# A change to a kernel

A Trainium2 kernel in Tile. Each change is traced through the code before it is run; then its result is given, and at the end why.

## The inputs

From the reference program:

~~~python
D_MODEL = 1024
BATCH = 1
SEQ = 1024
DEPTH = 1
FFN_HIDDEN = 2816
FFN_RESIDUAL_WEIGHT = 0.5
MLA_HEADS = 8
MLA_NOPE_DIM = 64
MLA_ROPE_DIM = 32
MLA_V_DIM = 64
Q_LORA_RANK = 192
KV_LORA_RANK = 128
ROPE_THETA = 10000.0
MAX_POS_OFFSET = 1024
FOX_HEADS = 8
FOX_HEAD_DIM = 64
FOX_WIDTH = FOX_HEADS * FOX_HEAD_DIM
FOX_BF_MIN = 1.0
FOX_BF_MAX = 6.0
MLA_WIDTH = MLA_HEADS * MLA_V_DIM
Q_BLOCK = 128
RMS_EPS = 1e-6
IN_SPLIT_SIZES = (Q_LORA_RANK, KV_LORA_RANK, MLA_ROPE_DIM,
                  FOX_WIDTH, FOX_WIDTH, FOX_WIDTH, FOX_HEADS,
                  D_MODEL, D_MODEL)
IN_WIDTH = sum(IN_SPLIT_SIZES)
kernel_name = "hybrid_mla_fox_macaron_gated"
_drawn_inputs = setup_inputs
def setup_inputs(seed: int = 0) -> dict:
    key = jax.random.key(seed)
    ks = iter(jax.random.split(key, 40))
    f32 = jnp.float32
    def w(shape, fan_in):
        return jax.random.normal(next(ks), (DEPTH,) + shape, f32) * (fan_in ** -0.5)
    def gain(*shape):
        return 1.0 + 0.02 * jax.random.normal(next(ks), (DEPTH,) + shape, f32)
    x = jax.random.normal(next(ks), (BATCH, SEQ, D_MODEL), f32)
    offsets = jax.random.randint(next(ks), (BATCH, 1), 0, MAX_POS_OFFSET, dtype=jnp.int32)
    positions = (offsets + jnp.arange(SEQ, dtype=jnp.int32)[None, :]).astype(jnp.int32)
    return {
        "x": x,
        "positions": positions,
        "ffn1_norm": gain(D_MODEL),
        "ffn1_w_gate": w((D_MODEL, FFN_HIDDEN), D_MODEL),
        "ffn1_w_up": w((D_MODEL, FFN_HIDDEN), D_MODEL),
        "ffn1_w_down": w((FFN_HIDDEN, D_MODEL), FFN_HIDDEN),
        "mix_norm": gain(D_MODEL),
        "w_in": w((D_MODEL, IN_WIDTH), D_MODEL),
        "mla_q_lat_norm": gain(Q_LORA_RANK),
        "mla_w_qb": w((Q_LORA_RANK, MLA_HEADS * (MLA_NOPE_DIM + MLA_ROPE_DIM)), Q_LORA_RANK),
        "mla_kv_lat_norm": gain(KV_LORA_RANK),
        "mla_w_kvb": w((KV_LORA_RANK, MLA_HEADS * (MLA_NOPE_DIM + MLA_V_DIM)), KV_LORA_RANK),
        "mla_q_nope_gain": gain(MLA_NOPE_DIM),
        "mla_q_rope_gain": gain(MLA_ROPE_DIM),
        "mla_k_nope_gain": gain(MLA_NOPE_DIM),
        "mla_k_rope_gain": gain(MLA_ROPE_DIM),
        "fox_q_gain": gain(FOX_HEAD_DIM),
        "fox_k_gain": gain(FOX_HEAD_DIM),
        "fox_b_f": jax.random.uniform(next(ks), (DEPTH, FOX_HEADS), f32, FOX_BF_MIN, FOX_BF_MAX),
        "w_branch_mla": w((MLA_WIDTH, D_MODEL), MLA_WIDTH),
        "w_branch_fox": w((FOX_WIDTH, D_MODEL), FOX_WIDTH),
        "b_gate": 0.02 * jax.random.normal(next(ks), (DEPTH, 2, D_MODEL), f32),
        "w_o": w((D_MODEL, D_MODEL), D_MODEL),
        "ffn2_norm": gain(D_MODEL),
        "ffn2_w_gate": w((D_MODEL, FFN_HIDDEN), D_MODEL),
        "ffn2_w_up": w((D_MODEL, FFN_HIDDEN), D_MODEL),
        "ffn2_w_down": w((FFN_HIDDEN, D_MODEL), FFN_HIDDEN),
    }
def setup_inputs(seed=0):
    import zlib
    import numpy as np
    out = dict(_drawn_inputs(seed))
    spreads = {}
    factors = {'ffn1_norm': 6.41,
     'mix_norm': 8.0,
     'mla_q_lat_norm': 8.0,
     'mla_kv_lat_norm': 8.0,
     'mla_q_nope_gain': 8.0,
     'mla_q_rope_gain': 8.0,
     'mla_k_nope_gain': 8.0,
     'mla_k_rope_gain': 8.0,
     'fox_q_gain': 8.0,
     'fox_k_gain': 8.0,
     'b_gate': 35.22,
     'ffn2_norm': 7.414}
    for name, (base, spread) in spreads.items():
        noise = np.random.default_rng([zlib.crc32(name.encode()), seed]).standard_normal(out[name].shape)
        drawn = base * np.exp(spread * noise) if base else spread * noise
        out[name] = __import__('jax').numpy.asarray(drawn.astype(out[name].dtype))
    for name, factor in factors.items():
        out[name] = (out[name] * factor).astype(out[name].dtype)
    return out
~~~

## The kernel

This version passes the check below. Parts that the changes do not touch are left out, as marked.

~~~python
from contextlib import contextmanager
import numpy as np
import concourse.bass as bass
import concourse.tile as tile
from concourse import mybir
from concourse.masks import make_causal_mask, make_identity, make_upper_triangular
F32 = mybir.dt.float32
F32R = mybir.dt.float32r
BF16 = mybir.dt.bfloat16
I32 = mybir.dt.int32
AF = mybir.ActivationFunctionType
ALU = mybir.AluOpType
AX = mybir.AxisListType
P = 128
T = 1024
NT = T // P
D = 1024
KD = D // P
HID = 2816
NH = HID // P
HEADS = 8
HD = 64
RD = 32
RH = RD // 2
QLAT = 192
KVLAT = 128
LATW = QLAT + KVLAT + RD + HEADS
QHD = HD + RD
EPS = 1e-6
MASK = -3.0e38
HALF = 512
C_FQ = QLAT + KVLAT + RD
C_FK = C_FQ + HEADS * HD
C_FV = C_FK + HEADS * HD
C_FL = C_FV + HEADS * HD
C_GM = C_FL + HEADS
C_GF = C_GM + D
class Layer:
    def __init__(self, tc, ins, out):
        self.tc = tc
        self.nc = tc.nc
        self.i = ins
        self.out = out
        self.bcount = 0
    def psa(self, name="psa"):
        return self.ps.tile([P, 1024], F32, tag="a", bufs=2, name=name)
    def psb(self, name="psb"):
        return self.ps.tile([P, 512], F32, tag="b", bufs=3, name=name)
    def psg(self, name="psg"):
        return self.ps.tile([P, 512], F32, tag="g", bufs=1, name=name)
    def psbg(self):
        self.bcount = (self.bcount + 1) % 4
        return self.psg() if self.bcount == 3 else self.psb()
    def slot(self, tag, dt=F32):
        bufs = {"u": 4, "v": 2, "act": 2, "wd": 2}[tag]
        return self.big.tile([P, 4096], dt, tag=tag, bufs=bufs, name="s_" + tag)
    def rsqrt(self, ss, inv_n):
        nc = self.nc
        n = ss.shape[1]
        a = self.sm.tile([P, 24], F32, tag="rs_a", bufs=2, name="rs_a")[:, :n]
        y = self.sm.tile([P, 24], F32, tag="rs_y", bufs=2, name="rs_y")[:, :n]
        t = self.sm.tile([P, 24], F32, tag="rs_t", bufs=2, name="rs_t")[:, :n]
# ... lines 63 to 69 left out
    def rsqrt1(self, ss, inv_n):
        nc = self.nc
        a, y, t, r = (self.sm.tile([P, 1], F32, tag="r1" + c, bufs=3, name="r1" + c) for c in "aytr")
        v = nc.vector
        v.tensor_scalar(out=a, in0=ss, scalar1=-0.5 * inv_n, scalar2=-0.5 * EPS, op0=ALU.mult, op1=ALU.add)
        nc.scalar.activation(y, ss, AF.Abs_reciprocal_sqrt, bias=self.eps, scale=inv_n)
        v.tensor_scalar(out=t, in0=y, scalar1=y, scalar2=a, op0=ALU.mult, op1=ALU.mult)
        v.tensor_scalar(out=r, in0=t, scalar1=1.5, scalar2=y, op0=ALU.add, op1=ALU.mult)
        return r
    @contextmanager
    def in_order(self, *engines):
# ... lines 81 to 86 left out
        for i in traced[start:]:
# ... lines 88 to 90 left out
            if e in prev:
                self.tc.add_manual_dep(
# ... lines 93 to 97 left out
    def follow(self, name):
        self.tc.add_manual_dep(
            self.nc.cur_bb.bb.instructions[-1], name,
            mybir.DependencyInfo(mybir.DependencyClass.NoSync, mybir.DependencyReason.DATA),
            reason="follow",
        )
    def mm3(self, out, lh, ll, rh, rl, start, stop):
        mm = self.nc.tensor.matmul
        mm(out, lhsT=lh, rhs=rh, start=start, stop=False)
        mm(out, lhsT=lh, rhs=rl, start=False, stop=False)
        mm(out, lhsT=ll, rhs=rh, start=False, stop=stop)
    def split_sb(self, hi, lo, src):
        self.nc.scalar.copy(hi, src)
        self.nc.vector.tensor_tensor(out=lo, in0=src, in1=hi, op=ALU.subtract)
    def run(self):
        tc = self.tc
        with tc.tile_pool(name="cst", bufs=1) as self.cst, \
                tc.tile_pool(name="sm", bufs=2) as self.sm, \
                tc.tile_pool(name="big", bufs=1) as self.big, \
                tc.tile_pool(name="ring", bufs=1) as self.ring, \
                tc.tile_pool(name="dram", bufs=1, space=bass.MemoryType.DRAM) as self.dram, \
                tc.tile_pool(name="ps", bufs=1, space=bass.MemoryType.PSUM) as self.ps:
            self.layer()
    def layer(self):
# ... lines 122 to 125 left out
        gc = self.ring.tile([KD, P], F32, tag="y", bufs=2, name="gc")
# ... lines 127 to 135 left out
        def tail(t):
            if t < 0:
                mix["g"] = self.gain("mix_norm")
                lat["w"] = self.in_weights("lat", None)
                return
            self.norm_tile(mix, t)
            if t >= 2:
                self.lat_tile(lat["w"], mix, t - 2)
# ... lines 144 to 155 left out
        ws.append(self.wo_weights(1, "v"))
        norm2 = self.norm_begin(x, self.gain("ffn2_norm"), ("act", "wd"), junk_y=True)
        first = [self.col_split(l) for l in self.ffn_loads("ffn2", 0)]
        for n in range(2):
# ... lines 160 to 166 left out
        def tail2(t):
            if t >= 0:
                cut = (0, HALF, D) if t == NT - 1 else (0, D)
                for e, f in zip(cut, cut[1:]):
                    self.nc.sync.dma_start(self.out[0][t * P:(t + 1) * P, e:f], x[t // 4][:, t % 4, e:f])
        self.ffn(x, norm2, "ffn2", "v", "u", first, tail2)
    def start(self, norm, loads, gc):
        ET = mybir.EngineType
        nc = self.nc
        diag = self.ring.tile([P, NT, P], F32, tag="atp", bufs=2, name="diag")
        ready = lambda t: self.norm_parts(norm, t, diag[:, t, :] if "vvvvvvvv"[t] == "d" else None, "vvvvvvvv"[t])
        self.g1 = self.cst.tile([P, KD, 1], F32, name="g1")
        with self.in_order(ET.Activation, ET.DVE, ET.PE):
            warm = self.psg("warm")
            for k in range(20):
                nc.tensor.transpose(warm[:, (k % 4) * P:(k % 4 + 1) * P], self.ident, self.ident)
            (s0, t0, c0), (s1, t1, c1), (s2, t2, c2), (s3, t3, c3) = (ready(t) for t in range(4))
            def gain():
                pc = self.psb("pgain")
                nc.tensor.transpose(pc[:, :KD], gc, self.ident[:KD, :KD])
                nc.vector.tensor_copy(self.g1[:, :, 0], pc[:, :KD])
            box = []
            pg, pu = self.psbg(), self.psbg()
            pair = slice(0, 256)
            a, b = (lambda o=o, k=k: self.high(o, box[k], norm["hi"][0], pair) for k, o in enumerate((pg, pu)))
            def w():
                for k in range(4):
                    nc.tensor.transpose(warm[:, (k % 4) * P:(k % 4 + 1) * P], self.ident, self.ident)
            w0 = lambda: box.append(self.col_split(loads[0], gain=self.g1, eng=nc.gpsimd, low=None))
            w1 = lambda: box.append(self.col_split(loads[1], gain=self.g1, eng=nc.gpsimd, low=None))
            for f in (s0, gain, t0, s1, t1, s2, c0, t2, s3, c1, w0, a, w1, t3, b, c2, c3):
                f()
            return self.first_half(norm, box, [ready(t) for t in range(4, NT)], (pg, pu))
    def first_half(self, norm, first, parts, begun=None):
# ... lines 201 to 203 left out
        hi, lo = hT[0][0], hT[1][0]
        cols = slice(256 if begun else 0, HALF)
        a, b = (lambda o=o, w=w: self.high(o, w, hi, cols) for o, w in ((pg, first[0]), (pu, first[1])))
        (ca, cb), (da, db) = (self.low(o, w, hi, lo) for o, w in ((pg, first[0]), (pu, first[1])))
# ... lines 208 to 216 left out
        return first, (pg, pu)
    def high(self, o, w, hi, cols=slice(0, HALF)):
        for k in range(KD):
            self.nc.tensor.matmul(
                o[:, cols], lhsT=w[0][:, k, :], rhs=hi[:, k, cols], start=k == 0 and cols.start == 0, stop=False
            )
    def low(self, o, w, hi, lo):
        def first():
            for k in range(KD):
                self.nc.tensor.matmul(o, lhsT=w[1][:, k, :], rhs=hi[:, k, :], start=False, stop=False)
        def second():
            for k in range(KD):
                self.nc.tensor.matmul(o, lhsT=w[0][:, k, :], rhs=lo[:, k, :], start=False, stop=k == KD - 1)
        return first, second
    def constants(self):
        nc = self.nc
        c = self.cst
        self.ident = c.tile([P, P], F32, name="ident")
        make_identity(nc, self.ident)
        self.eps = c.tile([P, 1], F32, name="eps")
        nc.gpsimd.memset(self.eps, EPS)
        warm = self.sm.tile([P, 1], F32, tag="ss", bufs=4, name="warm")
        nc.scalar.activation(warm, self.eps, AF.Abs_reciprocal_sqrt)
        d = self.dram
        self.xd = d.tile([T, D], F32, name="xd")
        self.latd = d.tile([NT, P, LATW], F32, name="latd")
        self.ad = d.tile([HEADS, 4, T], F32, name="ad")
        self.bd = d.tile([HEADS, 4, T], F32, name="bd")
        self.gd = d.tile([2, KD, P, T], F32, name="gd")
        self.fd = d.tile([2, 2, 4, P, T], F32, name="fd")
        self.mn = d.tile([2, 2, HEADS, HD, T], F32, name="mn")
        self.mr = d.tile([2, HEADS, RD, T], F32, name="mr")
        self.mk = d.tile([2, RD, T], F32, name="mk")
        self.vd = d.tile([2, NT, P, HEADS * P], F32, name="vd")
        self.rd = d.tile([2, 4, 2, T], F32, name="rd")
        self.atd = d.tile([2, 4, P, T], F32, name="atd")
    def constants2(self):
        nc = self.nc
        c = self.cst
        i = self.i
        self.maskb = c.tile([P, P], BF16, name="maskb")
        make_causal_mask(nc, self.maskb, mask_val=MASK)
        cols = c.tile([P, 8], F32, name="cols")
        self.halfpi, self.gq, self.gk, self.gqm, self.gkm = (cols[:, k:k + 1] for k in range(5))
        nc.gpsimd.memset(cols, 1.0)
        nc.gpsimd.memset(self.halfpi, float(np.float32(np.pi / 2)))
        for j in range(2):
            nc.sync.dma_start(self.gq[j * HD:(j + 1) * HD, :], i["fox_q_gain"].rearrange("a d -> d a"))
            nc.sync.dma_start(self.gk[j * HD:(j + 1) * HD, :], i["fox_k_gain"].rearrange("a d -> d a"))
            nc.sync.dma_start(self.gqm[j * HD:(j + 1) * HD, :], i["mla_q_nope_gain"].rearrange("a d -> d a"))
            nc.sync.dma_start(self.gkm[j * HD:(j + 1) * HD, :], i["mla_k_nope_gain"].rearrange("a d -> d a"))
        nc.vector.tensor_scalar(out=self.gq, in0=self.gq, scalar1=HD ** -0.5, scalar2=None, op0=ALU.mult)
        nc.vector.tensor_scalar(out=self.gqm, in0=self.gqm, scalar1=QHD ** -0.5, scalar2=None, op0=ALU.mult)
        self.bg = c.tile([P, 2, KD], F32, name="bg")
        for s in range(2):
            nc.sync.dma_start(self.bg[:, s, :], i["b_gate"][0, s].rearrange("(k p) -> p k", p=P))
        nc.vector.tensor_scalar(out=self.bg, in0=self.bg, scalar1=0.5, scalar2=None, op0=ALU.mult)
        f = self.sm.tile([4, P], F32, tag="self", bufs=1, name="self")
        one = self.sm.tile([2, HD], F32, tag="selo", bufs=1, name="selo")
        nc.gpsimd.memset(f, 0.0)
        nc.gpsimd.memset(one, 0.5)
        nc.sync.dma_start(f[0:2, :HD], one)
        nc.sync.dma_start(f[2:4, HD:], one)
        self.sel = c.tile([4, P], F32R, name="sel")
        nc.vector.tensor_copy(self.sel, f)
    def load_x(self, x, src, tiles):
        for t in tiles:
            self.nc.sync.dma_start(x[t // 4][:, t % 4, :], src[t * P:(t + 1) * P, :])
    def gain(self, name):
        g = self.ring.tile([P, D], F32, tag="atp", bufs=2, name="gain")
        self.nc.sync.dma_start(g, self.i[name].partition_broadcast(P)[:, 0, :])
        return g
    def norm_begin(self, x, g, tags, junk_y=False, spill=None):
        return dict(x=x, g=g, tags=tags, junk_y=junk_y, spill=spill, hi=[], lo=[])
    def norm_tile(self, st, t):
        for part in self.norm_parts(st, t):
            part()
    def norm_parts(self, st, t, diag=None, how=None):
        nc = self.nc
        hi, lo = st["hi"], st["lo"]
        if t % 4 == 0:
            for l in (hi, lo):
                l.append(self.slot(st["tags"][t // 4], F32R).rearrange("p (k n) -> p k n", k=KD))
        s = slice((t % 4) * P, (t % 4 + 1) * P)
        xt = st["x"][t // 4][:, t % 4, :]
        h, l = hi[-1][:, :, s], lo[-1][:, :, s]
        box = {}
        def scale():
# ... lines 305 to 308 left out
            else:
                y = self.ring.tile([P, D], F32, tag="y", bufs=2, name="y")
            box["y"] = y
            ss = self.sm.tile([P, 1], F32, tag="ss", bufs=4, name="ss")
# ... lines 313 to 321 left out
            elif how:
                {"v": nc.vector, "p": nc.gpsimd}[how].tensor_scalar(out=y, in0=xt, scalar1=r, scalar2=None, op0=ALU.mult)
            else:
                nc.vector.scalar_tensor_tensor(out=y, in0=xt, scalar=r, in1=st["g"], op0=ALU.mult, op1=ALU.mult)
        def transpose():
            ps = box["ps"] = self.psa().rearrange("p (k n) -> p k n", k=KD)
            for k in range(KD):
                yk = box["y"][:, k * P:(k + 1) * P]
                if diag is not None:
                    nc.tensor.matmul(ps[:, k, :], lhsT=yk, rhs=diag, start=True, stop=True)
                else:
                    nc.tensor.transpose(ps[:, k, :], yk, self.ident)
        def split():
            nc.scalar.copy(h, box["ps"])
            nc.vector.tensor_tensor(out=l, in0=box["ps"], in1=h, op=ALU.subtract)
        return scale, transpose, split
    def col_load(self, pieces):
        nc = self.nc
        st = self.ring.tile([P, 8, P], F32, tag="stg", bufs=2, name="stg")
        k0 = 0
        for src in pieces:
            nk = src.shape[1]
            nc.sync.dma_start(st[:, k0:k0 + nk, :], src)
            k0 += nk
        return st, k0
    def col_split(self, loaded, low=None, gain=None, eng=None):
        st, k0 = loaded
        if gain is not None:
            (eng or self.nc.gpsimd).tensor_tensor(
                out=st, in0=st, in1=gain.broadcast_to([P, KD, P]), op=ALU.mult
            )
        hi = self.ring.tile([P, 8, P], F32R, tag="whi", bufs=2, name="whi")
        lo = self.ring.tile([P, 8, P], F32R, tag="wlo", bufs=2, name="wlo")
        nc = self.nc
        nc.scalar.copy(hi[:, :k0], st[:, :k0])
        (low or nc.vector).tensor_tensor(out=lo[:, :k0], in0=st[:, :k0], in1=hi[:, :k0], op=ALU.subtract)
        return hi, lo
    def col_block(self, pieces):
        return self.col_split(self.col_load(pieces))
    def col_tile(self, w):
        return self.col_block([w.rearrange("(k p) n -> p k n", p=P)])
    def proj_half(self, o, wb, hT, n, ks=range(KD)):
        (wh, wl), (hi, lo) = wb, hT
        for k in ks:
            self.mm3(o, wh[:, k, :], wl[:, k, :], hi[n][:, k, :], lo[n][:, k, :], k == 0, k == KD - 1)
    def proj_T(self, wb, hT):
        ps = self.psa()
        for n in range(2):
            self.proj_half(ps[:, n * HALF:(n + 1) * HALF], wb, hT, n)
        return ps
    def ffn_loads(self, name, j, which=("gate", "up")):
        return [
            self.col_load([self.i[f"{name}_w_{s}"][0][:, j * P:(j + 1) * P].rearrange("(k p) n -> p k n", p=P)])
            for s in which
        ]
    def ffn(self, x, norm, name, atag, wtag, first, tail, gain=None):
# ... lines 378 to 380 left out
        CH = 2
        pend = None
        for c in range(NH // CH + 1):
            cur = None
            if c < NH // CH:
                act = self.slot(atag, F32R).rearrange("p (j s n) -> p j s n", j=CH, s=2)
                wds = self.slot(wtag, F32R).rearrange("p (j s n) -> p j s n", j=CH, s=2)
                for jj in range(CH):
                    j = c * CH + jj
                    if j == 0:
                        for n in range(2):
                            s = slice(n * HALF, (n + 1) * HALF)
                            blocks, (pg, pu) = first
                            if n == 1:
# ... lines 395 to 401 left out
                            a = self.ring.tile([P, HALF], F32, tag="y", bufs=2, name="a0")
# ... lines 403 to 410 left out
                    a = self.ring.tile([P, T], F32, tag="y", bufs=2, name="a")
# ... lines 412 to 415 left out
                for jj in range(CH):
                    j = c * CH + jj
                    st = self.ring.tile([P, D], F32, tag="stg", bufs=2, name="stgd")
# ... lines 419 to 443 left out
    def rope_tables(self, cos, sin, tmp):
        nc = self.nc
        v = nc.vector
        sm = self.sm
        inv = (10000.0 ** (-np.arange(RH) / RH)).astype(np.float32)
        fr = sm.tile([P, RH], F32, tag="fr", bufs=1, name="fr")
        for i in range(RH):
            nc.gpsimd.memset(fr[:, i:i + 1], float(inv[i]))
        pi = sm.tile([P, NT], I32, tag="pi", bufs=1, name="pi")
        nc.sync.dma_start(pi, self.i["positions"][0].rearrange("(t p) -> p t", p=P))
        pf = sm.tile([P, NT], F32, tag="pf", bufs=1, name="pf")
# ... lines 455 to 478 left out
    def rotate(self, dst, src, tabs, t):
        v = self.nc.vector
        nh = src.shape[1]
        tmp = self.sm.tile([P, HEADS, RH], F32, tag="rot", bufs=1, name="rot")[:, :nh, :]
# ... lines 483 to 488 left out
        v.tensor_tensor(out=d1, in0=x1, in1=c1, op=ALU.mult)
        v.tensor_tensor(out=d1, in0=d1, in1=tmp, op=ALU.subtract)
        v.tensor_tensor(out=tmp, in0=x1, in1=s1, op=ALU.mult)
        v.tensor_tensor(out=d2, in0=x2, in1=c2, op=ALU.mult)
        v.tensor_tensor(out=d2, in0=d2, in1=tmp, op=ALU.add)
    def in_weights(self, name, c0):
        nc = self.nc
# ... lines 496 to 499 left out
        for kk in range(KD // 2):
            ks = slice(2 * kk, 2 * kk + 2)
            st = self.ring.tile([P, 2, n], F32, tag="stg", bufs=2, name="stgi")
            if name == "lat":
                nc.sync.dma_start(st[:, :, :C_FQ], w_in[:, ks, :C_FQ])
                nc.sync.dma_start(st[:, :, C_FQ:], w_in[:, ks, C_FL:C_FL + HEADS])
            else:
                nc.sync.dma_start(st, w_in[:, ks, c0:c0 + n])
            nc.scalar.copy(wh[:, ks, :], st)
            nc.gpsimd.tensor_tensor(out=wl[:, ks, :], in0=st, in1=wh[:, ks, :], op=ALU.subtract)
        return wh, wl
    def in_tile(self, ps, w, hT, t, ks=range(KD)):
        (wh, wl), (hh, hl) = w, hT
        s = slice((t % 4) * P, (t % 4 + 1) * P)
        for k in ks:
            self.mm3(
                ps, hh[t // 4][:, k, s], hl[t // 4][:, k, s], wh[:, k, :], wl[:, k, :], k == 0, k == KD - 1,
            )
    def lat_tile(self, w, norm, t):
        ps = self.psbg()[:, :LATW]
        self.in_tile(ps, w, (norm["hi"], norm["lo"]), t)
        la = self.ring.tile([P, LATW], F32, tag="y", bufs=2, name="lat")
        self.nc.scalar.copy(la, ps)
        self.nc.sync.dma_start(self.latd[t], la)
    def in_proj(self, hT, gates):
        nc = self.nc
        groups = (("q", C_FQ), ("k", C_FK), ("v", C_FV))
        due = {}
        def stages(gen, at):
            for h in at:
                due.setdefault(h, []).append(lambda g=gen: next(g, None))
        for m in range(NT):
# ... lines 532 to 535 left out
        for h in range(2 * 3 * NT):
            gi, t, half = h // (2 * NT), h // 2 % NT, h % 2
            name, c0 = groups[gi]
            if t == 0 and half == 0:
                w = self.in_weights(name, c0)
                if gi == 0:
                    self.mla_weights()
            if half == 0:
                ps = self.psb("psin")
            self.in_tile(ps, w, hT, t, range(4 * half, 4 * half + 4))
            if half == 1:
                if name == "v":
                    vt = self.ring.tile([P, HEADS, P], F32R, tag="y", bufs=2, name="vtf")
# ... lines 549 to 561 left out
    def split_v(self, dst, src):
        nc = self.nc
        flat = dst.rearrange("p h c -> p (h c)").rearrange("p (g c) -> p g c", c=2 * P)
        s4 = src.rearrange("p (g j) d -> p g j d", j=2)
        for j in range(2):
            h = flat[:, :, j * 192:j * 192 + HD]
            l = flat[:, :, HD + j * HD:2 * HD + j * HD]
            nc.scalar.copy(h, s4[:, :, j, :])
            nc.vector.tensor_tensor(out=l, in0=s4[:, :, j, :], in1=h, op=ALU.subtract)
    def fox_qk(self, t, ps, name):
        nc = self.nc
        which, g = (0, self.gq) if name == "q" else (1, self.gk)
        yy = self.ring.tile([P, 2, HEADS, HD], F32, tag="y", bufs=2, name="qk")
# ... lines 575 to 577 left out
        ss = self.sm.tile([P, HEADS], F32, tag="ss8", bufs=2, name="ss8")
        nc.vector.tensor_reduce(out=ss, in_=sq, op=ALU.add, axis=AX.X)
        r = self.rsqrt(ss, 1.0 / HD)
        nc.vector.tensor_tensor(out=y, in0=src, in1=r.unsqueeze(2).broadcast_to([P, HEADS, HD]), op=ALU.mult)
# ... lines 582 to 584 left out
        for p in range(4):
            nc.tensor.transpose(pt[:, p * P:(p + 1) * P], yf[:, p * P:(p + 1) * P], self.ident)
        sp = self.ring.tile([P, 2, HALF], F32R, tag="atp", bufs=2, name="qks")
        nc.scalar.activation(sp[:, 0, :], pt, AF.Copy, scale=g)
# ... lines 589 to 596 left out
    def forget(self):
        nc = self.nc
        v = nc.vector
        N = NT * HEADS
        w = self.ring.tile([P, 8, N], F32, tag="stg", bufs=2, name="fg")
# ... lines 602 to 604 left out
        fb = self.sm.tile([P, HEADS], F32, tag="fb", bufs=1, name="fb")
        nc.sync.dma_start(fb, self.i["fox_b_f"].partition_broadcast(P)[:, 0, :])
        v.tensor_tensor(out=z3, in0=z3, in1=fb.unsqueeze(1).broadcast_to([P, NT, HEADS]), op=ALU.add)
        v.scalar_tensor_tensor(out=az, in0=z, scalar=-1.0, in1=z, op0=ALU.mult, op1=ALU.max)
        nc.scalar.activation(e, az, AF.Exp, scale=-1.0)
        v.tensor_scalar(out=u, in0=e, scalar1=1.0, scalar2=None, op0=ALU.add)
        nc.scalar.activation(l, u, AF.Ln)
        v.tensor_scalar(out=u, in0=u, scalar1=-1.0, scalar2=None, op0=ALU.add)
        v.tensor_scalar(out=m, in0=u, scalar1=0.0, scalar2=None, op0=ALU.is_equal)
        v.tensor_tensor(out=u, in0=u, in1=m, op=ALU.add)
        v.reciprocal(u, u)
        v.tensor_tensor(out=l, in0=l, in1=e, op=ALU.mult)
        v.tensor_tensor(out=l, in0=l, in1=u, op=ALU.mult)
        v.tensor_tensor(out=m, in0=m, in1=e, op=ALU.mult)
        v.tensor_tensor(out=l, in0=l, in1=m, op=ALU.add)
        lf, pre = w[:, 6, :], w[:, 7, :]
        v.scalar_tensor_tensor(out=lf, in0=z, scalar=0.0, in1=l, op0=ALU.min, op1=ALU.subtract)
        nc.gpsimd.memset(pre[:, :HEADS], 0.0)
        for t in range(1, NT):
            a, b = slice((t - 1) * HEADS, t * HEADS), slice(t * HEADS, (t + 1) * HEADS)
            nc.gpsimd.tensor_tensor(out=pre[:, b], in0=pre[:, a], in1=lf[:, a], op=ALU.add)
        to = self.ring.tile([P, 2, P], F32, tag="stg", bufs=2, name="tri")
        make_upper_triangular(nc, to[:, 0, :], 1.0, diag=True)
        nc.gpsimd.memset(to[:, 1, :], 1.0)
        yield
        ps = self.psb()
        nc.tensor.matmul(ps[:, :N], lhsT=to[:, 0, :], rhs=lf, start=True, stop=False)
        nc.tensor.matmul(ps[:, :N], lhsT=to[:, 1, :], rhs=pre, start=False, stop=True)
        c = self.sm.tile([P, N], F32, tag="cc", bufs=1, name="cc")
        v.tensor_copy(c, ps[:, :N])
        yield
        pa = self.psa()
        for t in range(NT):
            nc.tensor.transpose(
                pa[:HEADS, t * P:(t + 1) * P], c[:, t * HEADS:(t + 1) * HEADS], self.ident
            )
        pc = pa[:HEADS, :]
        ones = self.ring.tile([HEADS, T], F32, tag="stg", bufs=2, name="ones")
        nc.gpsimd.memset(ones, 1.0)
        for r in (1, 3):
            nc.sync.dma_start(self.ad[:, r, :], ones)
            nc.sync.dma_start(self.bd[:, r - 1, :], ones)
        for sgn, dst, r0 in ((1.0, self.ad, 0), (-1.0, self.bd, 1)):
            hi = self.ring.tile([HEADS, T], F32R, tag="stg", bufs=2, name="chi")
            nc.scalar.activation(hi, pc, AF.Copy, scale=sgn)
            nc.sync.dma_start(dst[:, r0, :], hi.bitcast(F32))
            lo = self.ring.tile([HEADS, T], F32R, tag="stg", bufs=2, name="clo")
            v.scalar_tensor_tensor(out=lo, in0=pc, scalar=sgn, in1=hi, op0=ALU.mult, op1=ALU.subtract)
            nc.sync.dma_start(dst[:, r0 + 2, :], lo.bitcast(F32))
    def mla_weights(self):
# ... lines 655 to 657 left out
        gb = self.slot("v")
        at = 0
        for name, n in (
            ("glat", QLAT + KVLAT), ("m_tab", 8 * P), ("m_la", LATW), ("m_qn", HEADS * QHD),
            ("m_kn", HEADS * QHD), ("m_qr", HEADS * RD), ("m_gr", 2 * RD), ("m_sq", HEADS * HD),
        ):
            setattr(self, name, gb[:, at:at + n])
            at += n
        for dst, src in (
            (self.glat[:, :QLAT], "mla_q_lat_norm"), (self.glat[:, QLAT:], "mla_kv_lat_norm"),
            (self.m_gr[:, :RD], "mla_q_rope_gain"), (self.m_gr[:, RD:], "mla_k_rope_gain"),
        ):
            nc.sync.dma_start(dst, i[src].partition_broadcast(P)[:, 0, :])
        cos, sin, tmp = (self.m_qn[:, k * P:(k + 1) * P] for k in range(3))
        self.rope_tables(cos, sin, tmp)
        self.tabs = []
        for s in range(2):
            tabs = [self.m_tab[:, (4 * s + k) * P:(4 * s + k + 1) * P] for k in range(4)]
            for tab, base, half in zip(tabs, (cos, sin, cos, sin), (0, 1, 1, 0)):
                g = self.m_gr[:, s * RD + half * RH:s * RD + half * RH + RH]
                v.tensor_tensor(
                    out=tab.rearrange("p (t f) -> p t f", t=NT), in0=base.rearrange("p (t f) -> p t f", t=NT),
                    in1=g.unsqueeze(1).broadcast_to([P, NT, RH]), op=ALU.mult,
                )
            self.tabs.append(tabs)
        wr = self.slot("v", F32R)
        QW = HEADS * QHD
# ... lines 685 to 688 left out
        w2 = self.ring.tile([P, 2, HALF], F32R, tag="whi", bufs=2, name="wkv2")
# ... lines 690 to 695 left out
        ):
            st = self.ring.tile([P, 1024], F32, tag="stg", bufs=2, name="stgm")[:src.shape[0], :src.shape[1]]
            nc.sync.dma_start(st, src)
            self.split_sb(hi, lo, st)
    def mla_proj(self, t):
# ... lines 701 to 704 left out
        W = QLAT + KVLAT
        kr = la[:, W:W + RD]
        ss = self.sm.tile([P, 4], F32, tag="ss4", bufs=2, name="ss4")
# ... lines 708 to 718 left out
        krr = self.sm.tile([P, 1, RD], F32, tag="krr", bufs=2, name="krr")
        self.rotate(krr, kr.unsqueeze(1), self.tabs[1], t)
        yield
        pt = self.psb()[:, :3 * P]
        for k, a in enumerate((0, P, QLAT)):
            nc.tensor.transpose(pt[:, k * P:(k + 1) * P], la[:, a:a + P], self.ident)
        lt = self.ring.tile([P, 2, 3 * P], F32R, tag="wlo", bufs=2, name="lt")
        nc.scalar.copy(lt[:, 0, :], pt)
        v.tensor_tensor(out=lt[:, 1, :], in0=pt, in1=lt[:, 0, :], op=ALU.subtract)
        q0, q1, kv = (
            [lt[:rows, s, k * P:(k + 1) * P] for s in range(2)] for k, rows in enumerate((P, QLAT - P, P))
        )
        yield
        QW = HEADS * QHD
        s24 = self.sm.tile([P, 3, HEADS], F32, tag="s24", bufs=2, name="s24")
        pq, pk = self.psa("psmq"), self.psa("psmk")
        for g in range(2):
            s = slice(g * QW // 2, (g + 1) * QW // 2)
            o = pq[:, g * HALF:g * HALF + QW // 2]
            self.mm3(o, q0[0], q0[1], self.wq[0][0][:, s], self.wq[0][1][:, s], True, False)
            self.mm3(o, q1[0], q1[1], self.wq[1][0][:, s], self.wq[1][1][:, s], False, True)
        for g in range(2):
            o = pk[:, g * HALF:(g + 1) * HALF]
            self.mm3(o, kv[0], kv[1], self.wkv[g][0], self.wkv[g][1], True, True)
        heads4 = lambda a: a.rearrange("p (g h d) -> p g h d", g=2, h=4)
        qp = pq.rearrange("p (g n) -> p g n", g=2)[:, :, :QW // 2].rearrange("p g (h d) -> p g h d", h=4)
        kp = pk.rearrange("p (h d) -> p h d", h=HEADS)
        W = HEADS * HD
# ... lines 747 to 750 left out
        sq = self.m_qn.rearrange("p (h d) -> p h d", h=HEADS)
        v.tensor_reduce(out=s24[:, 0, :], in_=sq[:, :, :HD], op=ALU.add, axis=AX.X)
        v.tensor_reduce(out=s24[:, 1, :], in_=sq[:, :, HD:], op=ALU.add, axis=AX.X)
        v.tensor_scalar(
            out=s24[:, 1, :], in0=s24[:, 1, :], scalar1=float(HD // RD), scalar2=None, op0=ALU.mult
        )
        sk = self.m_sq.rearrange("p (h d) -> p h d", h=HEADS)
        nc.scalar.activation(sk, kp[:, :, :HD], AF.Square)
        v.tensor_reduce(out=s24[:, 2, :], in_=sk, op=ALU.add, axis=AX.X)
        vt = self.ring.tile([P, HEADS, P], F32R, tag="wlo", bufs=2, name="vt")
        self.split_v(vt, kp[:, :, HD:])
# ... lines 762 to 772 left out
        self.rotate(qrr, self.m_qr.rearrange("p (h d) -> p h d", h=HEADS), self.tabs[0], t)
        tok = slice(t * P, (t + 1) * P)
        for which, nat, g, sc in (
            (0, self.m_qn, self.gqm, QHD ** -0.5), (1, self.m_kn[:, :W], self.gkm, 1.0)
        ):
# ... lines 778 to 784 left out
            hi = self.ring.tile([P, T], F32R, tag="whi", bufs=2, name="mhi")
            lo = self.ring.tile([P, T], F32R, tag="wlo", bufs=2, name="mlo")
# ... lines 787 to 807 left out
    def gate_steps(self, hT):
# ... lines 809 to 813 left out
        def prep(i):
            if i >= len(order):
                return
            s, d, n = order[i]
            if i > 0 and order[i - 1][:2] == (s, d):
                weights[i] = weights[i - 1]
            else:
                c0 = (C_GM, C_GF)[s] + d * P
                load = self.col_load([w_in[:, c0:c0 + P].rearrange("(k p) n -> p k n", p=P)])
                weights[i] = self.col_split(load, nc.gpsimd if i else nc.vector)
        def step(i, q):
            s, d, n = order[i]
            if q == 0:
                self.gps = self.psb("psgate") if i % 2 and i < 2 else self.psg("psgate")
                prep(i + 1)
            self.proj_half(self.gps, weights[i], hT, n, range(4 * q, 4 * q + 4))
            if q == 1:
                z = self.ring.tile([P, HALF], F32, tag="y", bufs=2, name="z")
                nc.scalar.activation(z, self.gps, AF.Tanh, bias=self.bg[:, s, d:d + 1], scale=0.5)
                nc.sync.dma_start(self.gd[s, d][:, n * HALF:(n + 1) * HALF], z)
        prep(0)
        return [lambda a=(i, q): step(*a) for i in range(len(order)) for q in range(2)]
    def branch_mla_steps(self):
        nc = self.nc
        box, state = {}, {}
        def piece(p):
            if p == 0:
                box["at"] = self.at_slots("u")
            self.split_at(box["at"], 0, p)
        def gates():
            self.mf = [self.slot("u").rearrange("p (k n) -> p k n", k=4) for _ in range(2)]
            for k in range(2):
                nc.sync.dma_start(self.mf[k], self.gd[0, 4 * k:4 * k + 4].rearrange("d p n -> p d n"))
        def prep(d):
            if d < KD:
                state[d] = self.branch_blocks(self.i["w_branch_mla"][0], d)
        def step(d, n, last=False):
            if n == 0 and d % 2 == 0:
                prep(d + 2)
            ps = self.branch_half(box["at"], state[d - d % 2], d, n, self.psbg() if last else self.psg())
            z = self.mf[d // 4][:, d % 4, n * HALF:(n + 1) * HALF]
            nc.vector.scalar_tensor_tensor(out=z, in0=z, scalar=1.0, in1=ps, op0=ALU.add, op1=ALU.mult)
        pieces = [lambda p=p: piece(p) for p in range(4)]
        return pieces, lambda: prep(0), gates, [lambda last=False, a=(d, n): step(*a, last) for d in range(KD) for n in range(2)]
    def attention(self, gates):
        nc = self.nc
# ... lines 860 to 864 left out
        GR = NT // 2
        def load(k):
            if k >= 2 * HEADS:
                return
            a, h = divmod(k, HEADS)
            if h % 2 == 0:
                vb = vbuf[:, (k // 2) % 2]
                nc.sync.dma_start(
                    vb.bitcast(F32), self.vd[a][:, :, h * P:(h + 2) * P].rearrange("t p c -> p t c")
                )
            ops[k] = self.mla_ops(h) if a == 0 else self.fox_ops(h)
# ... lines 876 to 882 left out
        for i in range(2 * HEADS * GR):
# ... lines 884 to 886 left out
            if g == 0:
                load(k + 1)
                if j == 0:
                    atp = self.ring.tile([P, T], F32, tag="atp", bufs=2, name="atp")
                    rs = self.sm.tile([P, NT, 2], F32, tag="rsum", bufs=2, name="rsum")
# ... lines 892 to 900 left out
            if i <= 55:
                while gates and done < total * (i + 1) / 55:
                    gates.pop(0)()
                    done += 1
                if len(gates) <= 8 and pieces:
                    pieces.pop(0)()
            else:
# ... lines 908 to 912 left out
                for _ in range(2 if i % 2 else 1):
                    if len(mla) > 5:
                        mla.pop(0)()
            if self.rest is not None and (i - 1) % GR == 1:
                self.rest()
                self.rest = None
            if late is not None:
                late[1]()
            late = self.later(a, h, g, j, pr, vbuf[:, (k // 2) % 2, :, j * P:(j + 1) * P], atp, rs)
        for f in late[0]:
            f()
        first = self.branch_blocks(self.i["w_branch_fox"][0], 0)
        late[1]()
        for f in mla:
            f(True)
        return first
    def mla_ops(self, h):
        ops = self.slot("wd", F32R).rearrange("p (s n) -> p s n", s=4)
        for which in range(2):
            for s in range(2):
                o = ops[:QHD, 2 * which + s, :].bitcast(F32)
                self.nc.sync.dma_start(o[:HD], self.mn[which, s, h])
                self.nc.sync.dma_start(o[HD:], self.mk[s] if which else self.mr[s, h])
        qh, ql, kh, kl = (ops[:QHD, s, :] for s in range(4))
        return [(qh, kh), (qh, kl), (ql, kh)]
    def fox_ops(self, h):
        nc = self.nc
        r = slice((h % 2) * HD, (h % 2 + 1) * HD)
        ops = self.slot("wd", F32R).rearrange("p (s n) -> p s n", s=4)
        a1, b1, a2, b2 = (ops[:, s, :] for s in range(4))
# ... lines 943 to 950 left out
    def scores(self, passes, i, j, rs, pbuf):
        nc = self.nc
        mm = nc.tensor.matmul
        n = (i + 1) * P
        q = slice(i * P, (i + 1) * P)
        at = P if n == HALF + P else 0
        ps = self.psa("pss")[:, at:]
        cuts = [0, max(n, 2 * P)] if n <= HALF else [0, HALF - at, n]
        for b, e in zip(cuts, cuts[1:]):
            last = e >= n
            for k, (a, bb) in enumerate(passes):
                mm(ps[:, b:e], lhsT=a[:, q], rhs=bb[:, b:e], start=k == 0, stop=k == len(passes) - 1)
            if last:
                nc.vector.tensor_tensor(out=ps[:, n - P:n], in0=ps[:, n - P:n], in1=self.maskb, op=ALU.add)
        nm = self.sm.tile([P, 1], F32, tag="nm", bufs=4, name="nm")
        nc.vector.tensor_reduce(out=nm, in_=ps[:, :n], op=ALU.max, axis=AX.X, negate=True)
        pn = pbuf[:, self.pcount % 4, :]
        self.pcount += 1
        nc.scalar.activation(pn[:, :n], ps[:, :n], AF.Exp, bias=nm, accum_out=rs[:, i, j:j + 1])
        return pn
    def later(self, a, h, g, j, pr, v, atp, rs):
        nc = self.nc
        mm = nc.tensor.matmul
        rows, other = slice(j * HD, (j + 1) * HD), slice((1 - j) * HD, (2 - j) * HD)
        slab = self.slot("v", F32R).rearrange("p (s c n) -> p s c n", s=2, c=4)
        def transposes(c):
            if c == 0:
                for s in range(2):
                    nc.gpsimd.memset(slab[:, s, g, :P].bitcast(F32), 0.0)
            pt = self.psb("pspt")
            for e, kt in enumerate((2 * c + 1, 2 * c)):
                for m in range(2):
                    if kt > 2 * g + m:
                        continue
                    o = e * 256 + m * P
                    nc.tensor.transpose(pt[:, o:o + P], pr[m][:, kt * P:(kt + 1) * P], self.ident)
            s0 = P if c == g else 0
            hi = slab[:, 0, c, s0:]
            nc.scalar.copy(hi, pt[:, s0:])
            nc.vector.tensor_tensor(out=slab[:, 1, c, s0:], in0=pt[:, s0:], in1=hi, op=ALU.subtract)
        def product():
            po = self.psb("pspv")[:, :256]
            for kt in range(2 * g + 2):
                c, e = kt // 2, 1 - kt % 2
                for s in range(2):
                    mm(
                        po, lhsT=v[:, kt, :], rhs=slab[:, s, c, e * 256:(e + 1) * 256],
                        start=kt == 0 and s == 0, stop=kt == 2 * g + 1 and s == 1,
                    )
            cs = slice(g * 256, (g + 1) * 256)
            tmp = self.sm.tile([P, 256], F32, tag="cmb", bufs=2, name="cmb")
            nc.scalar.copy(tmp[rows], po[other])
            nc.vector.tensor_tensor(out=atp[rows, cs], in0=po[rows], in1=tmp[rows], op=ALU.add)
            if g == NT // 2 - 1 and j == 1:
                self.finish_pair(a, h // 2, atp, rs)
        return [lambda c=c: transposes(c) for c in range(g + 1)], product
    def finish_pair(self, a, p, atp, rs):
        if (a, p) == (1, 3):
            return self.finish_last(atp, rs)
        nc = self.nc
        ri = self.sm.tile([P, 2, NT], F32, tag="rinv", bufs=1, name="rinv")
        nc.vector.reciprocal(ri.rearrange("p j t -> p t j"), rs)
        pr = self.psb()[:2 * NT, :P]
        nc.tensor.transpose(pr, ri.rearrange("p j t -> p (j t)"), self.ident)
        rt = self.ring.tile([2 * NT, P], F32, tag="y", bufs=2, name="rt")
        nc.scalar.mul(rt, pr, 0.5)
        nc.sync.dma_start(self.rd[a, p].rearrange("j (t q) -> (j t) q", t=NT), rt)
        def rest():
            rb = self.ring.tile([P, T], F32, tag="y", bufs=2, name="rb")
            for j in range(2):
                nc.sync.dma_start(rb[j * HD:(j + 1) * HD, :], self.rd[a, p, j:j + 1, :].partition_broadcast(HD)[:, 0, :])
            nc.gpsimd.tensor_tensor(out=atp, in0=atp, in1=rb, op=ALU.mult)
            nc.sync.dma_start(self.atd[a, p], atp)
        self.rest = rest
    def finish_last(self, atp, rs):
        nc = self.nc
        ri = self.sm.tile([P, NT, 2], F32, tag="rinv", bufs=1, name="rinv")
        nc.vector.reciprocal(ri, rs)
        rh = self.sm.tile([P, NT, 2, 2], F32R, tag="rhl", bufs=1, name="rhl")
        nc.vector.tensor_copy(rh[:, :, :, 0], ri)
        nc.vector.tensor_tensor(out=rh[:, :, :, 1], in0=ri, in1=rh[:, :, :, 0], op=ALU.subtract)
        rf = rh.bitcast(F32).rearrange("p t j s -> p t (j s)")
        for n in range(2):
            s = slice(n * HALF, (n + 1) * HALF)
            pr = self.psb()[:4, :]
            for m in range(4):
                nc.tensor.transpose(pr[:, m * P:(m + 1) * P], rf[:, 4 * n + m, :], self.ident)
            r2 = self.ring.tile([4, HALF], F32R, tag="y", bufs=2, name="r2")
            nc.scalar.copy(r2, pr)
            pb = self.psb()
            nc.tensor.matmul(pb, lhsT=self.sel, rhs=r2, start=True, stop=True)
            nc.vector.tensor_tensor(out=atp[:, s], in0=atp[:, s], in1=pb, op=ALU.mult)
        self.at_last = atp
    def at_slots(self, tag):
        return [self.slot(tag, F32R).rearrange("p (g n) -> p g n", g=4) for _ in range(2)]
    def split_at(self, at, a, p):
        if (a, p) == (1, 3):
            st = self.at_last
        else:
            st = self.ring.tile([P, T], F32, tag="stg", bufs=2, name="sta")
            self.nc.sync.dma_start(st, self.atd[a, p])
        self.split_sb(at[0][:, p, :], at[1][:, p, :], st)
    def branch_blocks(self, w, d):
        return self.col_block([w[:, e * P:(e + 1) * P].rearrange("(k p) n -> p k n", p=P) for e in (d, d + 1)])
    def branch_half(self, at, wb, d, n, ps):
        (ah, al), (wh, wl) = at, wb
        t = slice(n * HALF, (n + 1) * HALF)
        for k in range(4):
            kk = (d % 2) * 4 + k
            self.mm3(ps, wh[:, kk, :], wl[:, kk, :], ah[:, k, t], al[:, k, t], k == 0, k == 3)
        return ps
    def gate(self, s, d):
        z = self.ring.tile([P, T], F32, tag="y", bufs=2, name="sg")
        self.nc.sync.dma_start(z, self.gd[s, d])
        return z
    def branch_fox(self, first, hook):
        nc = self.nc
        at = self.at_slots("v")
        for p in range(4):
            self.split_at(at, 1, p)
        blocks = {0: first}
        prep = lambda d: blocks.update({d: self.branch_blocks(self.i["w_branch_fox"][0], d)}) if d < KD else None
# ... lines 1073 to 1075 left out
        for d in range(KD):
# ... lines 1077 to 1082 left out
            for n in range(2):
                t = slice(n * HALF, (n + 1) * HALF)
                ps = self.branch_half(at, w, d, n, self.psbg())
                nc.vector.scalar_tensor_tensor(out=g[:, t], in0=g[:, t], scalar=1.0, in1=ps, op0=ALU.add, op1=ALU.mult)
                nc.vector.tensor_tensor(out=g[:, t], in0=g[:, t], in1=self.mf[d // 4][:, d % 4, t], op=ALU.add)
                self.split_sb(hi[n][:, d, :], lo[n][:, d, :], g[:, t])
        return hi, lo
    def wo_weights(self, n, tag):
        wo = self.i["w_o"][0].rearrange("(k p) n -> p k n", p=P)
        wh = self.slot(tag, F32R).rearrange("p (k n) -> p k n", k=KD)
        wl = self.slot(tag, F32R).rearrange("p (k n) -> p k n", k=KD)
        for kk in range(KD // 2):
            ks = slice(2 * kk, 2 * kk + 2)
            st = self.ring.tile([P, 2, HALF], F32, tag="stg", bufs=2, name="stgo")
            self.nc.sync.dma_start(st, wo[:, ks, n * HALF:(n + 1) * HALF])
            self.split_sb(wh[:, ks, :], wl[:, ks, :], st)
        return wh, wl
    def w_o(self, x, mixed, ws, t, n):
        mh, ml = mixed
        s = slice((t % 4) * P, (t % 4 + 1) * P)
        c = slice(n * HALF, (n + 1) * HALF)
        po = self.psbg()
        for k in range(KD):
            self.mm3(
                po, mh[t // 4][:, k, s], ml[t // 4][:, k, s], ws[n][0][:, k, :], ws[n][1][:, k, :],
                k == 0, k == KD - 1,
            )
        xt = x[t // 4][:, t % 4, c]
        self.nc.vector.tensor_tensor(out=xt, in0=po, in1=xt, op=ALU.add)
_INS = [
    "x", "positions", "ffn1_norm", "ffn1_w_gate", "ffn1_w_up", "ffn1_w_down", "mix_norm", "w_in",
# ... lines 1114 to 1117 left out
def kernel(**inputs):
    import concourse.bacc as _bacc
    from concourse.bass_utils import run_bass_kernel_spmd as _run
    nc = _bacc.Bacc("TRN2", target_bir_lowering=False, num_devices=1)
    arrays, args = {}, {}
    for name in _INS:
        a = np.ascontiguousarray(inputs[name])
        arrays[f"in_{name}_dram"] = a
        args[name] = nc.dram_tensor(
            f"in_{name}_dram", a.shape, mybir.dt.from_np(a.dtype), kind="ExternalInput"
        ).ap()
    out = nc.dram_tensor("out_0_dram", (1, T, D), F32, kind="ExternalOutput").ap()
# ... lines 1130 to 1134 left out
~~~

## The check

Each version is built for the chip and then run in the instruction-level simulator with its race detector on. The run must end, and the outputs must be finite and agree with the reference within bounds. A version can fail by a data race, a semaphore race, a deadlock, NaN or inf, wrong values, a read of memory that it has not written, or a refusal by the build. The simulator fills memory that was never written with NaN and refuses most reads of bytes that still belong to an earlier tile. Tile gives a tile its slot at its first write; tiles of one tag take their slots in the order in which the code first writes them, while other ready work may be reordered; a deadlock over slots is found when the kernel is built. The race detector takes semaphore waits and drains, with what follows from them, as order. Queue order serves between TensorE's matmuls and transposes, except in the row-tile case below; on another engine it does not order a compute instruction's write after an earlier compute instruction's read, whatever the distance. It also counts as data races, when nothing orders them, two engines on one PSUM bank and 32-partition quadrant, reads included; two matmuls from different row tiles of one tiling mode into one bank and quadrant; and two Pool instructions in which different Q7 cores both read or both write the same 16 partitions, the cores being counted from each operand's start partition. A wait on an engine's compute instruction covers its earlier compute instructions. Most reads of SBUF or PSUM bytes last written under another tensor's name are refused, padding included.

## Change 1, to the kernel above

~~~diff
--- before.py
+++ after.py
@@ -271,14 +271,6 @@
         for s in range(2):
             nc.sync.dma_start(self.bg[:, s, :], i["b_gate"][0, s].rearrange("(k p) -> p k", p=P))
         nc.vector.tensor_scalar(out=self.bg, in0=self.bg, scalar1=0.5, scalar2=None, op0=ALU.mult)
-        f = self.sm.tile([4, P], F32, tag="self", bufs=1, name="self")
-        one = self.sm.tile([2, HD], F32, tag="selo", bufs=1, name="selo")
-        nc.gpsimd.memset(f, 0.0)
-        nc.gpsimd.memset(one, 0.5)
-        nc.sync.dma_start(f[0:2, :HD], one)
-        nc.sync.dma_start(f[2:4, HD:], one)
-        self.sel = c.tile([4, P], F32R, name="sel")
-        nc.vector.tensor_copy(self.sel, f)
     def load_x(self, x, src, tiles):
         for t in tiles:
             self.nc.sync.dma_start(x[t // 4][:, t % 4, :], src[t * P:(t + 1) * P, :])
@@ -630,7 +622,7 @@
         ps = self.psb()
         nc.tensor.matmul(ps[:, :N], lhsT=to[:, 0, :], rhs=lf, start=True, stop=False)
         nc.tensor.matmul(ps[:, :N], lhsT=to[:, 1, :], rhs=pre, start=False, stop=True)
-        c = self.sm.tile([P, N], F32, tag="cc", bufs=1, name="cc")
+        c = z
         v.tensor_copy(c, ps[:, :N])
         yield
         pa = self.psa()
@@ -974,9 +966,6 @@
         rows, other = slice(j * HD, (j + 1) * HD), slice((1 - j) * HD, (2 - j) * HD)
         slab = self.slot("v", F32R).rearrange("p (s c n) -> p s c n", s=2, c=4)
         def transposes(c):
-            if c == 0:
-                for s in range(2):
-                    nc.gpsimd.memset(slab[:, s, g, :P].bitcast(F32), 0.0)
             pt = self.psb("pspt")
             for e, kt in enumerate((2 * c + 1, 2 * c)):
                 for m in range(2):
@@ -989,18 +978,22 @@
             nc.scalar.copy(hi, pt[:, s0:])
             nc.vector.tensor_tensor(out=slab[:, 1, c, s0:], in0=pt[:, s0:], in1=hi, op=ALU.subtract)
         def product():
-            po = self.psb("pspv")[:, :256]
-            for kt in range(2 * g + 2):
+            po = self.psb("pspv")
+            for kt in range(2 * g + 1):
                 c, e = kt // 2, 1 - kt % 2
                 for s in range(2):
                     mm(
-                        po, lhsT=v[:, kt, :], rhs=slab[:, s, c, e * 256:(e + 1) * 256],
-                        start=kt == 0 and s == 0, stop=kt == 2 * g + 1 and s == 1,
+                        po[:, :256], lhsT=v[:, kt, :], rhs=slab[:, s, c, e * 256:(e + 1) * 256],
+                        start=kt == 0 and s == 0, stop=False,
                     )
-            cs = slice(g * 256, (g + 1) * 256)
-            tmp = self.sm.tile([P, 256], F32, tag="cmb", bufs=2, name="cmb")
-            nc.scalar.copy(tmp[rows], po[other])
-            nc.vector.tensor_tensor(out=atp[rows, cs], in0=po[rows], in1=tmp[rows], op=ALU.add)
+            mm(po[:, 256:], lhsT=v[:, 2 * g + 1, :], rhs=slab[:, :, g, P:2 * P], start=False, stop=True)
+            tmp = self.sm.tile([P, 4 * P], F32, tag="cmb", bufs=2, name="cmb")[rows]
+            nc.scalar.copy(tmp, po[other])
+            nc.vector.tensor_tensor(out=tmp, in0=po[rows], in1=tmp, op=ALU.add)
+            at = atp[rows, g * 256:(g + 1) * 256]
+            nc.gpsimd.tensor_copy(at[:, :P], tmp[:, :P])
+            nc.gpsimd.tensor_tensor(out=tmp[:, P:2 * P], in0=tmp[:, P:2 * P], in1=tmp[:, 2 * P:3 * P], op=ALU.add)
+            nc.gpsimd.tensor_tensor(out=at[:, P:], in0=tmp[:, P:2 * P], in1=tmp[:, 3 * P:], op=ALU.add)
             if g == NT // 2 - 1 and j == 1:
                 self.finish_pair(a, h // 2, atp, rs)
         return [lambda c=c: transposes(c) for c in range(g + 1)], product
@@ -1024,6 +1017,14 @@
         self.rest = rest
     def finish_last(self, atp, rs):
         nc = self.nc
+        f = self.ring.tile([4, P], F32, tag="stg", bufs=2, name="self")
+        one = self.ring.tile([2, HD], F32, tag="stg", bufs=2, name="selo")
+        nc.gpsimd.memset(f, 0.0)
+        nc.gpsimd.memset(one, 0.5)
+        nc.sync.dma_start(f[0:2, :HD], one)
+        nc.sync.dma_start(f[2:4, HD:], one)
+        sel = self.ring.tile([4, P], F32R, tag="atp", bufs=2, name="sel")
+        nc.vector.tensor_copy(sel, f)
         ri = self.sm.tile([P, NT, 2], F32, tag="rinv", bufs=1, name="rinv")
         nc.vector.reciprocal(ri, rs)
         rh = self.sm.tile([P, NT, 2, 2], F32R, tag="rhl", bufs=1, name="rhl")
@@ -1038,7 +1039,7 @@
             r2 = self.ring.tile([4, HALF], F32R, tag="y", bufs=2, name="r2")
             nc.scalar.copy(r2, pr)
             pb = self.psb()
-            nc.tensor.matmul(pb, lhsT=self.sel, rhs=r2, start=True, stop=True)
+            nc.tensor.matmul(pb, lhsT=sel, rhs=r2, start=True, stop=True)
             nc.vector.tensor_tensor(out=atp[:, s], in0=atp[:, s], in1=pb, op=ALU.mult)
         self.at_last = atp
     def at_slots(self, tag):
~~~

### Trace

1. Hunks in order.
 - `constants2`: drops `f`, `one` and `self.sel` (sm tags "self" and "selo", cst tile "sel") with their Pool memsets, two DMAs and a DVE copy.
 - `forget`: `c = z` replaces the sm tile "cc".
 - `transposes`: drops the Pool zeroing of `slab[:, s, g, :P]`.
 - `product`: `po` is now the whole 512-column bank. The last key tile goes to columns 256..511, "cmb" grows to 512 columns, and a Pool copy and two Pool adds finish into `atp`.
 - `finish_last`: builds `f` and `one` in tag "stg" and `sel` in tag "atp", and the matmul takes `sel`.

2. `self.sel` had one reader, the matmul in `finish_last`, which now names `sel`. Every byte of `f` is written first by `nc.gpsimd.memset(f, 0.0)`. The two DMAs then overlay [0:2, :64] and [2:4, 64:] from a filled `one`, and `tensor_copy(sel, f)` casts to F32R. Each write comes before its read under its own name, and Tile tracks these dependencies.

3. Can the slots in `finish_last` block? At that point "atp" holds pair (1,3). The other slot held pair (1,2), whose last reader is the DMA in `rest`. That was called in the loop by `if self.rest is not None and (i - 1) % GR == 1`, during the next head. `sel` takes that slot. For "stg", the earlier `branch_blocks` tile ends with its split, so two slots become free for `f` and `one`. `one` ends at its DMAs and `f` at the cast. No circular wait shows.

4. `c = z`: is `z` still needed? Its last printed read is `out=lf, in0=z`, before the first yield. The rows `lf` = `w[:, 6, :]` and `pre` = `w[:, 7, :]` are read by the two matmuls before the copy out of `ps`. The line defining `z` is left out, but it is used with `l` and `u` as a flat operand, so slicing `t * HEADS` fits. The cost is that `w` keeps a "stg" slot past the second yield. `to` ends at the matmuls, so later "stg" tiles have the other slot, and the transposes that free `w` need only `c` and a "psa" slot. The generator's caller is left out; the printed lines show no cycle.

5. Removed memset: who now reads `slab[:, s, g, :P]`? For c == g, `s0` = 128, so columns 128..511 are written.
 - g=0: kt=0 gives c=0, e=1, columns 256:512, written. The last matmul reads `slab[:, :, 0, P:2 * P]`, written.
 - g=1: kt=0 and 1 read chunk 0, which is full because `s0` is 0. kt=2 reads chunk 1, columns 256:512.
 - g=3: kt=6 reads chunk 3, columns 256:512, and the end reads 128:256.
 The unwritten quarter is never read.

6. Accumulation bits: is the `start=False` write to `po[:, 256:]` safe? The matmul at kt=0, s=0 has `start=True`, and the Trainium skill's PSUM page says first_mm clears the bits of the whole 2 KiB bank over the written quadrants. All four quadrants are written, and the new columns have clear bits, so the last matmul overwrites. 512 fp32 is exactly one bank. `po[:, :256]` never gets `stop=True` of its own, but the last matmul in the same bank has it, and the same page gives last_mm no observable effect on hardware.

7. Values: columns 0..127 hold query tile 2g, which has no key tile 2g+1. Columns 128..255 hold tile 2g+1 without its last key tile. Columns 256..383 and 384..511 hold that key tile's hi and lo parts. The Pool lines copy the first group and add the other three. The cross-half add over `rows` and `other` is linear, so the sum equals the old one. The rhs is [128, 2, 128], 256 moving columns against 256 outputs.

8. Operands: Pool touches only `tmp` and `at`, both SBUF. ACT reads `po[other]`. DVE then reads `po[rows]`, which lies in other quadrants and waits for `tmp`. Space: "cmb" adds 2 × 1024 = 2048 bytes. Removed are 512 + 256 + 512 + 256 = 1536, so net growth is 512 bytes.

9. Neighbours on Pool: the new instructions work on `[rows]`. For j=0 they start at partition 0. For j=1 they start at 64, so by the check's counting core 0 handles 64..79 and core 3 handles 112..127. A full 128-partition Pool instruction starting at 0 has core 4 on 64..79. Do such instructions occur nearby? `prep` calls `self.col_split(load, nc.gpsimd if i else nc.vector)`, whose low part is a Pool subtract over `lo[:, :k0]`, all 128 partitions. `rest` multiplies the whole `atp` on Pool.

10. How often do they meet? The loop pops gate steps up to i = 55. Each s, d pair spans four steps, since n and q each have two values, so a fresh subtract comes about every three or four trips or oftener, odd heads included. An odd head has four products with j=1.

11. Does anything order a gate subtract G with a following j=1 Pool copy? The copy waits for the DVE add, which waits for the ACT copy. The ACT copy waits for PE and for the Pool readers of the "cmb" slot two products back. None of these names G when G falls between the last two products. G's result is read by gate matmuls of a later entry, because `prep(i + 1)` runs one entry ahead, so PE has not yet waited for it. In the other direction, G waits for its "stg" DMA, its ACT copy and slot releases. The data are disjoint (`lo` against `atp`, `st` against `tmp`), so Tile has no dependency on shared bytes to sync.

12. Does queue order close it? The skill's GPSIMD page says consecutive Pool instructions are not a barrier between Q7 cores: a core starts the next instruction once its own share is done. So without a wait between them core 0 may still write 64..79 of `atp` while core 4 writes 64..79 of `lo`. The check names two Pool instructions in which different cores both write the same 16 partitions, and states it without requiring shared bytes, as with its PSUM bank rule. Before the change, the printed Pool operands all start at partition 0, so cores and partitions matched.

13. `rest` after a j=1 product on the same `atp` is a true dependency on bytes, which Tile tracks, so that pair is ordered. The gate pairs have no such dependency.

14. Weighing: values, written bits, unwritten slab columns, slots and space close. The open place is the Pool work at partition 64 for odd heads beside full-width Pool subtracts, with no shared bytes between them. It is uncertain if the rule is held to shared bytes. The forecast is a reported data race on Pool.

Verdict before the run: it fails with a data race (chance of passing: 38 in 100).

### Result

The version deadlocked.

~~~text
DeadlockException: Deadlock detected!
Tile whi_11735 (needed by I-11737, InstTensorCopy from kernel.py::348) is waiting for a slot of tag 'whi' (without tag= or offset=, a tile's tag is its name) of pool 'ring' (bufs=2); all of that tag's slots are held by whi_11379, whi_11545.
Tile selo_11762 (needed by I-11764, InstMemset from kernel.py::1023) is waiting for a slot of tag 'stg' of pool 'ring' (bufs=2); all of that tag's slots are held by self_11761, stg_11732.
If the tiles on a line above must be live at the same time, raise bufs= for their tag or give some of them another tag.
  line 1131, in kernel: with tile.TileContext(nc) as tc:
~~~

## Trying a fix

The message gives two waits. whi_11735, wanted by the ACT copy in col_split, needs a 'whi' slot held by whi_11379 and whi_11545. selo_11762, wanted by the memset of one, needs a 'stg' slot held by self_11761 and stg_11732. attention calls branch_blocks for the fox weights, then late[1](), then the remaining mla steps. Those steps read the two old whi tiles, so stg_11732 stays until some run. Their psbg() tiles of tag "b" follow finish_last's pb, whose matmul needs sel, hence f, hence the DMAs out of one. Step 3 wrongly took that split as finished. Moving f and one to "stg" closed the ring: one slot is available there, two are asked for. Repair: one needs another slot. Tag "y" serves: rb has gone before, and r2 follows.

~~~diff
--- before.py
+++ after.py
@@ -1019,5 +1019,5 @@
         nc = self.nc
         f = self.ring.tile([4, P], F32, tag="stg", bufs=2, name="self")
-        one = self.ring.tile([2, HD], F32, tag="stg", bufs=2, name="selo")
+        one = self.ring.tile([2, HD], F32, tag="y", bufs=2, name="selo")
         nc.gpsimd.memset(f, 0.0)
         nc.gpsimd.memset(one, 0.5)
~~~

With f alone in "stg" and one in "y", sel can be built while stg_11732 waits; pb then clears and the mla steps release a whi slot. one ends at its two DMAs, so both r2 tiles still find "y" slots, and no space is added. The larger risk is a fault the build hid: steps 9 to 12 describe Pool instructions starting at partition 64 beside full-width gate subtracts, which this patch leaves alone. Chance of passing: 36 in 100.

The patched version passed the check.

The run confirms that moving `one` off "stg" is enough to end the deadlock; it tests no other hunk alone. The patched version was not run on a chip. The patch cures the fault and keeps every hunk of the change. An `r2` may wait for the DMAs out of `one`. Moving `f` to "y" instead is another possible place; it was not tried. That the old `whi` readers wait behind `pb` is inferred: `psbg` gives one tile in four to tag "g", and where its count stands at these steps rests on lines left out. The larger risk of the forecast, the Pool race, was not reported.

## Why change 1 failed

The rule that decides the case starts from the check's: a tile gets its slot at its first write, and tiles of one tag are first written in code order. For the tiles in the message, which are read last, a slot is free only when its holder's last reader has run. Before the change `finish_last` put nothing in `stg`. `f` and `one` had `sm` tags of their own, written in `constants2`, so `sel` was ready long before the fox load.

On a chip. The build stops while the instructions are being ordered, so no program exists and nothing reaches a chip.

The trace in hindsight. Step 3 failed. "The earlier `branch_blocks` tile ends with its split, so two slots become free" assumed that the split could run, though it needs a slot of another two-slot tag. Counting `whi` at the end of `attention` gives two older blocks plus `first`: three for two slots.

Step 14's "slots and space close" is false for the slots, by the same error. Its forecast of a data race on Pool is not borne out. The patched version keeps the Pool lines on `tmp` and `at` and the Pool subtract in `col_split`, so it has the pairing of steps 9 to 12, and the check reported no race. What orders the pair, or whether they meet, was not established, so step 11 may have missed a wait. The patched version also keeps `c = z`, so holding `w` longer, as step 4 weighed, closed no cycle.

To carry over. When a change adds tiles to a tag with a fixed number of slots in code called between a load and the readers that free its split's slots, list each holder and where its last reader is written. A holder is not free until its last reader has run, and that reader may itself need a slot of another tag.
